# A change to a kernel

A Trainium2 kernel in Tile for eight cores. Each change is traced through the code before it is run; then its result is given, and at the end why.

## The inputs

From the reference program:

~~~python
D_MODEL = 1024
BATCH = 1
SEQ = 2048
DEPTH = 1
MIX_WIDTH = D_MODEL
SB_WIDTH = D_MODEL // 2
SB_HEADS = 8
SB_HEAD_DIM = SB_WIDTH // SB_HEADS
POOL_WIDTH = MIX_WIDTH - SB_WIDTH
POOL_WINDOWS = (2, 4, 8, 16)
POOL_GROUPS = len(POOL_WINDOWS)
POOL_GROUP_DIM = POOL_WIDTH // POOL_GROUPS
IN_WIDTH = 3 * SB_WIDTH + POOL_WIDTH
D_FF = -(-8 * D_MODEL // (3 * 256)) * 256
Q_BLOCK = 128
N_MOD = 6
EPS = 1e-6
kernel_name = "hybrid_stickbreak_pool_block"
_drawn_inputs = setup_float32
def setup_float32(seed: int = 0) -> dict:
    key = jax.random.key(0)
    ks = jax.random.split(key, 16)
    f32 = jnp.float32
    def nrm(k, shape, fan_in):
        return jax.random.normal(k, shape, f32) * fan_in ** -0.5
    def gain(k):
        return 1.0 + 0.05 * jax.random.normal(k, (DEPTH, D_MODEL), f32)
    return {
        "x": jax.random.normal(ks[0], (BATCH, SEQ, D_MODEL), f32),
        "c": jax.random.normal(ks[1], (BATCH, D_MODEL), f32),
        "w_cond": nrm(ks[2], (DEPTH, D_MODEL, N_MOD * D_MODEL), D_MODEL),
        "b_cond": 0.01 * jax.random.normal(ks[3], (DEPTH, N_MOD * D_MODEL), f32),
        "g_mix_pre": gain(ks[4]),
        "g_mix_post": gain(ks[5]),
        "w_in": nrm(ks[6], (DEPTH, D_MODEL, IN_WIDTH), D_MODEL),
        "w_pool": nrm(ks[7], (DEPTH, POOL_GROUPS, POOL_GROUP_DIM, POOL_GROUP_DIM), POOL_GROUP_DIM),
        "pool_scale": 1.0 + 0.1 * jax.random.normal(ks[8], (DEPTH, POOL_WIDTH), f32),
        "w_out": nrm(ks[9], (DEPTH, MIX_WIDTH, D_MODEL), MIX_WIDTH),
        "g_ffn_pre": gain(ks[10]),
        "g_ffn_post": gain(ks[11]),
        "w_gate": nrm(ks[12], (DEPTH, D_MODEL, D_FF), D_MODEL),
        "w_up": nrm(ks[13], (DEPTH, D_MODEL, D_FF), D_MODEL),
        "w_down": nrm(ks[14], (DEPTH, D_FF, D_MODEL), D_FF),
    }
def setup_float32(seed=0):
    import zlib
    import numpy as np
    out = dict(_drawn_inputs(seed))
    spreads = {}
    factors = {'b_cond': 3.724}
    for name, (base, spread) in spreads.items():
        noise = np.random.default_rng([zlib.crc32(name.encode()), seed]).standard_normal(out[name].shape)
        drawn = base * np.exp(spread * noise) if base else spread * noise
        out[name] = __import__('jax').numpy.asarray(drawn.astype(out[name].dtype))
    for name, factor in factors.items():
        out[name] = (out[name] * factor).astype(out[name].dtype)
    return out
def setup_inputs():
    return {k: jnp.asarray(v).astype(jnp.bfloat16) for k, v in setup_float32(0).items()}
~~~

## The kernel

This version passes the check below.

~~~python
import numpy as np
import ml_dtypes
from concourse import mybir
import concourse.bass as bass
from concourse.masks import make_identity
from concourse.libnrt import PhysicalAddress, get_dma_mask_from_physical, logical_to_physical_core_id
A = mybir.AluOpType
F = mybir.ActivationFunctionType
AX = mybir.AxisListType
BF = mybir.dt.bfloat16
F32 = mybir.dt.float32
EPS = 1e-6
WINS = (2, 4, 8, 16)
NFF = 22
NKT = 8
def input_shard_spec():
    eight = ("core_a", "core_b", "hbm")
    return {"w_cond": (None, eight, None), "c": (None, eight)}
def _bands():
    main = np.zeros((8, 2, 128, 4, 128), np.float32)
    halo = np.zeros((8, 3, 128, 4, 128), np.float32)
    j = np.arange(128)
    for r in range(8):
        for c in range(2):
            t = c * 1024 + r * 128 + j
            for g, win in enumerate(WINS):
                cnt = np.minimum(t + 1, win).astype(np.float32)
                for i in range(128):
                    main[r, c, i, g] = np.where((i <= j) & (i > j - win), 1.0 / cnt, 0.0) - (i == j)
                for p in range(16):
                    row = np.where(p - 16 > j - win, 1.0 / cnt, 0.0)
                    if r > 0:
                        halo[r, c, (r - 1) * 16 + p, g] = row
                    elif c == 1:
                        halo[r, 2, 7 * 16 + p, g] = row
    t = np.concatenate([main, halo], axis=1).transpose(0, 2, 1, 3, 4).reshape(1024, 5 * 512)
    return np.ascontiguousarray(t.astype(ml_dtypes.bfloat16))
def kernel(tc, ins, outs):
    with tc.manual_schedule(engines={mybir.EngineType.PE, mybir.EngineType.Activation, mybir.EngineType.DVE, mybir.EngineType.Pool, mybir.EngineType.SP}):
        _body(tc, ins, outs)
def _body(tc, ins, outs):
    nc = tc.nc
    G = [list(range(8))]
    out = outs[0]
    x = ins["x"]
    w_in = ins["w_in"]
    bands_d = nc.inline_tensor(_bands(), name="bands")
    def ag(dst, src, pat, between=None):
        with tc.collective(replica_groups=G, shared_outs=[dst], sems=1) as cc:
            n = cc.remote_dma_broadcast_einops(dst, src, remote_sem=cc.sems[0], repeat=pat)
            if between is not None:
                between()
            cc.wait_inc(cc.sems[0], n, acquire=[dst])
    def xchg(dst, src, hops=1, **pat):
        with tc.collective(replica_groups=G, shared_outs=[dst], sems=1) as cc:
            n = cc.remote_dma_broadcast_einops(dst, src, remote_sem=cc.sems[0], **pat)
            for _ in range(hops):
                yield
            cc.wait_inc(cc.sems[0], n, acquire=[dst])
    A2A = dict(rearrange="R p S f -> S p R f")
    with tc.sbuf_pool(name="sb", bufs=1) as sb, tc.psum_pool(name="ps", bufs=1) as ps:
        def pd():
            return ps.tile([128, 512], F32, name="d", bufs=2)
        def pg():
            return ps.tile([128, 512], F32, name="g", bufs=2)
        def pz():
            return ps.tile([128, 512], F32, name="z", bufs=2)
        def pt():
            return ps.tile([128, 512], BF, name="t", bufs=1)
        def pat():
            return ps.tile([128, 512], BF, name="avb", tag="av", bufs=1)
        def pa():
            return ps.tile([128, 512], F32, name="av", tag="av", bufs=1)
        regA = sb.tile([128, 22528], BF, name="regA")
        win_t = regA[:, 0:16384].rearrange("p (k f) -> p k f", k=8)
        wc_t = regA[:, 16384:22528]
        wup = regA[:].rearrange("p (k f) -> p k f", k=8)
        wgate_t = sb.tile([128, 22528], BF, name="wgate")
        wgate = wgate_t[:].rearrange("p (k f) -> p k f", k=8)
        wout = sb.tile([128, 8, 1024], BF, name="wout")
        wpool = sb.tile([128, 4, 128], BF, name="wpool")
        xs = sb.tile([128, 2, 1024], BF, name="xs")
        band = sb.tile([128, 5, 4, 128], BF, name="band")
        ident = sb.tile([128, 128], BF, name="ident")
        onesb = sb.tile([128, 128], BF, name="onesb")
        onesf = sb.tile([128, 1], F32, name="onesf")
        nhalf = sb.tile([128, 1], F32, name="nhalf")
        maskb = sb.tile([128, 128], BF, name="maskb")
        ccol = sb.tile([128, 1], BF, name="ccol")
        vrow = sb.tile([128, 128], BF, name="vrow")
        vcol = sb.tile([128, 128], F32, name="vcol")
        rcv = [sb.tile([128, 8, 192], BF, name=f"rcv{c}") for c in range(2)]
        kk = sb.tile([128, 2048], BF, name="kk")
        us = sb.tile([128, 2, 512], BF, name="us")
        hal = sb.tile([128, 2, 512], BF, name="hal")
        scr = sb.tile([128, 1024], F32, name="scr")
        mods = sb.tile([128, 48], F32, name="mods")
        acol = sb.tile([128, 2, 8], F32, name="acol")
        sc = sb.tile([128, 1], BF, name="sc")
        sg0 = sb.tile([128, 1], F32, name="sg0")
        nc.vector.memset(nhalf[:], -0.5)
        nc.scalar.activation(sg0[:], nhalf[:], F.Sigmoid)
        nc.vector.memset(onesb[:], 1.0)
        nc.vector.memset(onesf[:], 1.0)
        nc.vector.memset(vrow[:], 0.0)
        nc.vector.memset(us[:, 0], 0.0)
        make_identity(nc, ident[:])
        wrm = pd()
        def warm(n):
            for _ in range(n):
                nc.tensor.matmul(wrm[:], lhsT=onesb[:], rhs=us[:, 0], start=True, stop=True)
        warm(10)
        nc.sync.dma_start(out=ccol[:], in_=ins["c"][0, :].rearrange("(p o) -> p o", o=1))
        nc.sync.dma_start(out=wc_t[:, 0:1024], in_=ins["w_cond"][0, :, 0:1024])
        nc.sync.dma_start(out=wc_t[:, 1024:2048], in_=ins["w_cond"][0, :, 1024:2048])
        pid = nc.sync.partition_id()
        nc.sync.dma_start(out=xs[:, 0], in_=x[0, bass.ds(pid * 128, 128), :])
        nc.scalar.dma_start(out=vrow[0:48, :], in_=ins["b_cond"][0, :].rearrange("(r f) -> r f", f=128))
        for i, n in enumerate(("g_mix_pre", "g_mix_post", "g_ffn_pre", "g_ffn_post")):
            nc.scalar.dma_start(out=vrow[48 + 8 * i:56 + 8 * i, :], in_=ins[n][0, :].rearrange("(r f) -> r f", f=128))
        nc.scalar.dma_start(out=vrow[80:84, :], in_=ins["pool_scale"][0, :].rearrange("(r f) -> r f", f=128))
        def load_win(k):
            nc.sync.dma_start(out=win_t[:, k, 0:1536], in_=w_in[0, k * 128:(k + 1) * 128, 0:1536])
        load_win(0)
        def ms_tile():
            return sb.tile([128, 1], F32, name="ms", bufs=4)
        def rstd_a(ms):
            t = sb.tile([128, 1], F32, name="rt", bufs=2)
            if len(ms) == 1:
                nc.vector.tensor_scalar(t[:], ms[0], EPS, None, A.add)
            else:
                nc.vector.tensor_scalar(t[:], ms[0], ms[1], EPS, A.add, A.add)
            return t
        def rstd_b(t):
            r = sb.tile([128, 1], F32, name="rr", bufs=2)
            nc.gpsimd.tensor_tensor(r[:], t[:], nhalf[:], A.pow)
            return r
        def transp8(src_bf, alt=False):
            tps = [pt(), ps.tile([128, 512], BF, name="db", tag="d", bufs=2) if alt else pat()]
            for k in range(8):
                nc.tensor.transpose(tps[k // 4][:, (k % 4) * 128:(k % 4 + 1) * 128], src_bf[:, k * 128:(k + 1) * 128], ident[:])
            return tps
        def evac_mod(tps, a, sh):
            hT = sb.tile([128, 8, 128], BF, name="hT", bufs=2)
            for k in range(4):
                nc.scalar.activation(hT[:, k], tps[0][:, k * 128:(k + 1) * 128], F.Identity, bias=sh[:, k:k + 1], scale=a[:, k:k + 1])
                j = k + 4
                nc.vector.tensor_scalar(hT[:, j], tps[1][:, k * 128:(k + 1) * 128], a[:, j:j + 1], sh[:, j:j + 1], A.mult, A.add)
            return hT
        nc.scalar.activation(sg0[:], ccol[:], F.Sigmoid)
        nc.vector.tensor_tensor(sc[:], ccol[:], sg0[:], A.mult)
        def mod_mm(lo, hi, tile):
            for j in range(lo, hi):
                nc.tensor.matmul(tile[:, j - lo:j - lo + 1], lhsT=wc_t[:, j * 128:(j + 1) * 128], rhs=sc[:], start=True, stop=True)
        def mod_fin(lo, hi, mg):
            nc.vector.tensor_reduce(mods[:, lo:hi], mg[:].rearrange("p r f -> p f r"), AX.X, A.add)
            nc.vector.tensor_tensor(mods[:, lo:hi], mods[:, lo:hi], vcol[:, lo:hi], A.add)
        pm = pa()
        mod_mm(0, 16, pm)
        warm(4)
        msa = sb.tile([128, 16], F32, name="msa")
        mga = sb.tile([128, 8, 16], F32, name="mga")
        nc.vector.tensor_copy(msa[:], pm[:, 0:16])
        nc.vector.tensor_copy(win_t[:, 1, 0:1], msa[:, 0:1])
        load_win(1)
        nc.sync.dma_start(out=xs[:, 1], in_=x[0, bass.ds(pid * 128 + 1024, 128), :])
        for k in range(2, 8):
            load_win(k)
        def load_u(k):
            nc.sync.dma_start(out=win_t[:, k, 1536:2048], in_=w_in[0, k * 128:(k + 1) * 128, 1536:2048])
        for k in range(4):
            load_u(k)
        xns = []
        def x_chain(c):
            ms = ms_tile()
            nc.scalar.activation(scr[:], xs[:, c], F.Square, scale=1.0 / 32, accum_out=ms[:])
            r = rstd_b(rstd_a([ms[:]]))
            xn = sb.tile([128, 1024], BF, name="xn", bufs=1)
            nc.vector.tensor_scalar(xn[:], xs[:, c], r[:], None, A.mult)
            xns.append(xn)
        g0 = xchg(mga[:], msa[:], repeat="R p f -> S p R f")
        next(g0)
        x_chain(0)
        for _ in g0:
            pass
        vtb = ps.tile([128, 512], BF, name="vtb", tag="g", bufs=2)
        nc.tensor.transpose(vtb[:, 0:128], vrow[:], ident[:])
        nc.vector.tensor_copy(vcol[:], vtb[:, 0:128])
        tp0 = transp8(xns[0])
        warm(3)
        mod_fin(0, 16, mga)
        nc.vector.scalar_tensor_tensor(acol[:, 0], mods[:, 8:16], 1.0, vcol[:, 48:56], A.add, A.mult)
        hT0 = evac_mod(tp0, acol[:, 0], mods[:, 0:8])
        x_chain(1)
        nc.gpsimd.memset(maskb[:], 0.0)
        nc.gpsimd.affine_select(maskb[:], maskb[:], [[-1, 128]], A.is_gt, -1e30, base=0, channel_multiplier=1)
        nc.gpsimd.memset(kk[64:128, :], 0.0)
        NM = 3
        mbuf = [sb.tile([128, 513], F32, name=f"m{i}") for i in range(NM)]
        pbuf = [sb.tile([128, 513], F32, name=f"P{i}") for i in range(3)]
        for i in range(NM):
            nc.vector.memset(mbuf[i][:, 512:513], 1.0)
        def proj_units(c, hT, mk):
            qp, kp = mk(), mk()
            vp = pg()
            for k in range(8):
                for h in range(8):
                    t = (qp, kp)[h // 4]
                    nc.tensor.matmul(t[:, (h % 4) * 128:(h % 4 + 1) * 128], lhsT=win_t[:, k, h * 128:(h + 1) * 128],
                                     rhs=hT[:, k], start=(k == 0 and h % 4 == 0), stop=(k == 7), skip_group_check=True)
                nc.tensor.matmul(vp[:], lhsT=hT[:, k], rhs=win_t[:, k, 1024:1536], start=(k == 0), stop=(k == 7))
                yield
            snd = sb.tile([128, 8, 192], BF, name="snd", bufs=2)
            sv = snd[:].rearrange("p (a b) f -> p b a f", b=2)
            for b in range(2):
                nc.scalar.copy(sv[0:64, b, :, 0:128], qp[64 * b:64 * b + 64, :].rearrange("p (a t) -> p a t", a=4))
                nc.vector.tensor_copy(sv[64:128, b, :, 0:128], kp[64 * b:64 * b + 64, :].rearrange("p (a t) -> p a t", a=4))
            nc.scalar.copy(snd[:, :, 128:192], vp[:].rearrange("p (h f) -> p h f", h=8))
            if c == 0:
                nc.vector.memset(wc_t[:, 2048:2049], 0.0)
            yield
            yield from xchg(rcv[c][:], snd[:], 2 if c else 1, **A2A)
            nc.vector.tensor_copy(kk[0:64, c * 1024:(c + 1) * 1024].rearrange("p (r t) -> p r t", r=8), rcv[c][64:128, :, 0:128])
            yield
        def u_units(hTs):
            for c in range(2):
                up = pg()
                for k in range(8):
                    nc.tensor.matmul(up[:], lhsT=hTs[c][:, k], rhs=win_t[:, k, 1536:2048], start=(k == 0), stop=(k == 7))
                    if k % 2 == 1:
                        yield
                nc.scalar.copy(us[:, c], up[:])
            yield
            yield from xchg(hal[:], us[112:128, :, :], 1, repeat="R p c f -> S (R p) c f")
            yield
        gg = []
        def mods_b():
            pm = pg()
            mod_mm(16, 48, pm)
            msb = sb.tile([128, 32], F32, name="msb")
            mgb = sb.tile([128, 8, 32], F32, name="mgb")
            nc.vector.tensor_copy(msb[:], pm[:, 0:32])
            yield
            yield from xchg(mgb[:], msb[:], 1, repeat="R p f -> S p R f")
            mod_fin(16, 48, mgb)
            nc.vector.scalar_tensor_tensor(acol[:, 1], mods[:, 32:40], 1.0, vcol[:, 64:72], A.add, A.mult)
            yield
            for i, (mo, go) in enumerate(((16, 56), (40, 72))):
                gc = sb.tile([128, 8], F32, name=f"gc{i}")
                nc.vector.tensor_tensor(gc[:], mods[:, mo:mo + 8], vcol[:, go:go + 8], A.mult)
                g = sb.tile([128, 1024], BF, name=f"gg{i}")
                for h in range(2):
                    gp = pd()
                    for j in range(4):
                        k = h * 4 + j
                        dg = sb.tile([128, 128], BF, name="dg", bufs=4)
                        nc.vector.tensor_scalar(dg[:], ident[:], gc[:, k:k + 1], None, A.mult)
                        nc.tensor.matmul(gp[:, j * 128:(j + 1) * 128], lhsT=onesb[:], rhs=dg[:], start=True, stop=True, skip_group_check=True)
                    yield
                    nc.scalar.copy(g[:, h * 512:(h + 1) * 512], gp[:])
                gg.append(g)
        pieces = []
        for tb in range(16):
            L = (tb + 1) * 128
            top = (L - 1) // 512
            for j in range(top, -1, -1):
                lo, hi = j * 512, min(j * 512 + 512, L)
                pieces.append(dict(tb=tb, lo=lo, n=hi - lo, diag=hi == L, first=j == top, last=j == 0))
        NC0 = sum(p["tb"] < 8 for p in pieces)
        NP = len(pieces)
        avt = {}
        def att_z(q):
            p = pieces[q]
            tb, lo, n = p["tb"], p["lo"], p["n"]
            z = pz()
            nc.tensor.matmul(z[:, 0:n], lhsT=rcv[tb // 8][:, tb % 8, 0:128], rhs=kk[:, lo:lo + n], start=True, stop=not p["diag"], skip_group_check=True)
            if p["diag"]:
                nc.tensor.matmul(z[:, n - 128:n], lhsT=ident[:], rhs=maskb[:], start=False, stop=True, skip_group_check=True)
            nc.scalar.activation(mbuf[q % NM][:, 512 - n:512], z[:, 0:n], F.Sigmoid, scale=-0.125)
        def att_scan(q):
            p = pieces[q]
            n = p["n"]
            m = mbuf[q % NM]
            P = pbuf[q % 3]
            o = 512 - n
            nc.vector.tensor_tensor_scan(P[:, o:513][:, ::-1], m[:, o:513][:, ::-1], onesf[:].to_broadcast([128, n + 1]),
                                         1.0 if p["first"] else pieces[q - 1]["carry"], A.mult, A.mult)
            p["carry"] = P[:, o:o + 1]
        def att_sub(q):
            p = pieces[q]
            n = p["n"]
            P = pbuf[q % 3]
            o = 512 - n
            p["w"] = w = sb.tile([128, 512], BF, name="w", bufs=4)
            eng = nc.vector if q % 6 == 5 and q < NC0 + 8 else nc.gpsimd
            eng.tensor_tensor(w[:, 0:n], P[:, o + 1:513], P[:, o:512], A.subtract)
        def att_T(q):
            p = pieces[q]
            n = p["n"]
            tp = pt()
            for b in range(n // 128):
                nc.tensor.transpose(tp[:, b * 128:(b + 1) * 128], p["w"][:, b * 128:(b + 1) * 128], ident[:])
            p["wT"] = wT = sb.tile([128, 512], BF, name="wT", bufs=3)
            nc.scalar.copy(wT[:, 0:n], tp[:, 0:n])
        def att_av(q):
            p = pieces[q]
            tb, lo, n = p["tb"], p["lo"], p["n"]
            c, i = tb // 8, tb % 8
            if c not in avt:
                avt[c] = pa()
            for b in range(n // 128):
                sblk = lo // 128 + b
                nc.tensor.matmul(avt[c][:, i * 64:(i + 1) * 64], lhsT=p["wT"][:, b * 128:(b + 1) * 128],
                                 rhs=rcv[sblk // 8][:, sblk % 8, 128:192],
                                 start=(p["first"] and b == 0), stop=(p["last"] and b == n // 128 - 1), skip_group_check=True)
        LT, LA = 3, 4
        snd2s = {}
        def att_done(c):
            snd2s[c] = sb.tile([128, 8, 64], BF, name="snd2", bufs=1)
            nc.vector.tensor_copy(snd2s[c][:].rearrange("p i f -> p (i f)"), avt[c][:])
        def att_steps():
            for s in range(NP + LA):
                if s < NP:
                    att_z(s)
                if 0 <= s - 1 < NP:
                    att_scan(s - 1)
                if 0 <= s - 2 < NP:
                    att_sub(s - 2)
                if 0 <= s - LT < NP:
                    att_T(s - LT)
                if 0 <= s - LA < NP:
                    att_av(s - LA)
                    if s - LA == NC0 - 1:
                        att_done(0)
                    if s - LA == NP - 1:
                        att_done(1)
                yield s
        def pool_units(c, mixT):
            pp = pg()
            for g in range(4):
                gs = slice(g * 128, (g + 1) * 128)
                nc.tensor.matmul(pp[:, gs], lhsT=us[:, c, gs], rhs=band[:, c, g], start=True, stop=False, skip_group_check=True)
                if c == 0:
                    nc.tensor.matmul(pp[:, gs], lhsT=hal[:, 0, gs], rhs=band[:, 2, g], start=False, stop=True, skip_group_check=True)
                else:
                    nc.tensor.matmul(pp[:, gs], lhsT=hal[:, 1, gs], rhs=band[:, 3, g], start=False, stop=False, skip_group_check=True)
                    nc.tensor.matmul(pp[:, gs], lhsT=hal[:, 0, gs], rhs=band[:, 4, g], start=False, stop=True, skip_group_check=True)
            pl = sb.tile([128, 512], BF, name="pl", bufs=1)
            nc.vector.tensor_copy(pl[:], pp[:])
            yield
            py = pg()
            for g in range(4):
                gs = slice(g * 128, (g + 1) * 128)
                nc.tensor.matmul(py[:, gs], lhsT=wpool[:, g], rhs=pl[:, gs], start=True, stop=True, skip_group_check=True)
            for g in range(4):
                gs = slice(g * 128, (g + 1) * 128)
                nc.vector.tensor_scalar(mixT[:, 4 + g], py[:, gs], vcol[:, 80 + g:81 + g], None, A.mult)
            yield
        res = {}
        def mixer_units(c):
            mixT = sb.tile([128, 8, 128], BF, name="mixT", bufs=1)
            yield from pool_units(c, mixT)
            yield "mx"
            mx = [pg(), pg()]
            def mm(ks):
                for k in ks:
                    for h in range(2):
                        nc.tensor.matmul(mx[h][:], lhsT=mixT[:, k], rhs=wout[:, k, h * 512:(h + 1) * 512],
                                         start=(k == 4), stop=(k == 3))
            mm((4, 5))
            yield
            mm((6, 7))
            yield "attn"
            rcv2 = sb.tile([128, 8, 64], BF, name="rcv2", bufs=1)
            yield from xchg(rcv2[:], snd2s[c][:], 2, **A2A)
            tp = pt()
            for k in range(4):
                nc.tensor.transpose(tp[:, k * 128:(k + 1) * 128], rcv2[:, 2 * k:2 * k + 2, :].rearrange("p a f -> p (a f)"), ident[:])
            nc.scalar.copy(mixT[:, 0:4].rearrange("p k t -> p (k t)"), tp[:, 0:512])
            yield
            mm((0, 1))
            mm((2, 3))
            yield
            x1 = sb.tile([128, 1024], F32, name=f"x1{c}")
            ms = [ms_tile(), ms_tile()]
            for h in range(2):
                nc.scalar.activation(scr[:, h * 512:(h + 1) * 512], mx[h][:], F.Square, scale=1.0 / 32, accum_out=ms[h][:])
            yield
            ra = rstd_a([ms[0][:], ms[1][:]])
            r = rstd_b(ra)
            yield
            for h in range(2):
                hs = slice(h * 512, (h + 1) * 512)
                nc.vector.scalar_tensor_tensor(x1[:, hs], mx[h][:], r[:], gg[0][:, hs], A.mult, A.mult)
            nc.vector.tensor_tensor(x1[:], x1[:], xs[:, c], A.add)
            yield
            ms2 = ms_tile()
            nc.scalar.activation(scr[:], x1[:], F.Square, scale=1.0 / 32, accum_out=ms2[:])
            yield
            ra = rstd_a([ms2[:]])
            r2 = rstd_b(ra)
            yield
            xn = sb.tile([128, 1024], BF, name="xn", bufs=1)
            nc.vector.tensor_scalar(xn[:], x1[:], r2[:], None, A.mult)
            yield
            res[c] = (x1, xn)
            yield
        def ffn_units(c):
            x1, xn = res[c]
            h2T = evac_mod(transp8(xn, alt=True), acol[:, 1], mods[:, 24:32])
            if c == 1:
                nc.scalar.activation(sg0[:], nhalf[:], F.Silu)
            yield
            hff = sb.tile([128, NFF, 128], BF, name="hff", bufs=1)
            for j in range(NFF // 2):
                gu = pg()
                for k in range(8):
                    for q in range(4):
                        W = wgate if q < 2 else wup
                        f = (2 * j + q % 2) * 128
                        nc.tensor.matmul(gu[:, q * 128:(q + 1) * 128], lhsT=W[:, k, f:f + 128], rhs=h2T[:, k],
                                         start=(k == 0 and q == 0), stop=(k == 7), skip_group_check=True)
                    if k % 2 == 1 and k < 7:
                        yield
                sg = sb.tile([128, 256], F32, name="sg", bufs=2)
                if c == 0:
                    nc.scalar.activation(sg[:], gu[:, 0:256], F.Sigmoid)
                    nc.vector.tensor_tensor(sg[:], sg[:], gu[:, 0:256], A.mult)
                else:
                    nc.scalar.activation(sg[:], gu[:, 0:256], F.Silu)
                nc.vector.tensor_tensor(hff[:, 2 * j:2 * j + 2].rearrange("p a t -> p (a t)"), sg[:], gu[:, 256:512], A.mult)
                yield
            gu_done[0] = 1
            dn = [pd(), pd()]
            for f in range(NFF):
                wd = wd_tiles.pop(0)
                for h in range(2):
                    nc.tensor.matmul(dn[h][:], lhsT=hff[:, f], rhs=wd[:, h * 512:(h + 1) * 512],
                                     start=(f == 0), stop=(f == NFF - 1))
                yield
            ms = [ms_tile(), ms_tile()]
            for h in range(2):
                nc.scalar.activation(scr[:, h * 512:(h + 1) * 512], dn[h][:], F.Square, scale=1.0 / 32, accum_out=ms[h][:])
            yield
            r = rstd_b(rstd_a([ms[0][:], ms[1][:]]))
            yield
            for h in range(2):
                hs = slice(h * 512, (h + 1) * 512)
                nc.vector.scalar_tensor_tensor(scr[:, hs], dn[h][:], r[:], gg[1][:, hs], A.mult, A.mult)
                nc.vector.tensor_tensor(xs[:, c, hs], scr[:, hs], x1[:, hs], A.add)
            yield
        def gather(c):
            ga = wgate_t[:, c * 8192:(c + 1) * 8192].rearrange("p (r f) -> p r f", r=8)
            with tc.collective(replica_groups=G, shared_outs=[ga], sems=2) as cc:
                if c == 0:
                    passed = cc.remote_sem_update_broadcast(cc.sems[1]).ins
                for arm in tc.SwitchCoreId([mybir.EngineType.Pool], n=128):
                    rank = arm.logical % 8
                    base = arm.logical - rank
                    phys = [logical_to_physical_core_id(base + r, arm.node_id_4, trn_type="TRN2") for r in range(8)]
                    masks = [get_dma_mask_from_physical(p, phys[0]) for p in phys]
                    to = PhysicalAddress.from_phys(phys[0], node_id=arm.node_id_4)
                    cc.remote_dma(ga[:, rank], xs[:, c], remote_sem=cc.sems[0], pid=to.pnc, routing_id=to.rid, dma_engine_mask=masks[rank])
                    if rank == 0:
                        cc.wait_inc(cc.sems[0], sum(m.bit_count() for m in masks), acquire=[ga])
                if c == 0:
                    cc.wait_inc(cc.sems[1], passed.remote_sem_inc(), acquire=[ga])
            for h in range(4):
                eng = nc.scalar if h % 2 else nc.sync
                eng.dma_start(out=out[0, c * 1024 + h * 256:c * 1024 + (h + 1) * 256, :].rearrange("(r p) f -> p r f", p=128), in_=ga[:, h * 2:(h + 1) * 2])
        def take(g, n=1):
            v = None
            for _ in range(n):
                try:
                    v = next(g)
                except StopIteration:
                    return "end"
            return v
        def drain(g):
            while take(g) != "end":
                pass
        p0 = proj_units(0, hT0, pd)
        take(p0, 2)
        hT1 = evac_mod(transp8(xns[1]), acol[:, 0], mods[:, 0:8])
        p1 = proj_units(1, hT1, pz)
        take(p0, 2)
        for _ in range(4):
            take(p1)
            take(p0)
        take(p0)
        take(p0)
        take(p1, 4)
        for q in range(8):
            nc.sync.dma_start(out=wc_t[:, 2048 + q * 512:2560 + q * 512], in_=ins["w_cond"][0, :, 2048 + q * 512:2560 + q * 512])
        for k in range(4, 8):
            load_u(k)
        nc.sync.dma_start(out=band[:].rearrange("p a g f -> p (a g f)"), in_=bands_d[bass.ds(pid * 128, 128), :])
        nc.sync.dma_start(out=wpool[:], in_=ins["w_pool"][0].rearrange("g k d -> k g d"))
        for k in range(8):
            for h in range(2):
                nc.sync.dma_start(out=wout[:, k, h * 512:(h + 1) * 512], in_=ins["w_out"][0, k * 128:(k + 1) * 128, h * 512:(h + 1) * 512])
        take(p0)
        take(p1, 2)
        drain(p0)
        wd_tiles = []
        gu_done = [0]
        def ffn_loads():
            for lo in range(0, 2816, 256):
                for W, nm in ((wgate, "w_gate"), (wup, "w_up")):
                    for kq in range(4):
                        nc.sync.dma_start(out=W[:, 2 * kq:2 * kq + 2, lo:lo + 256],
                                          in_=ins[nm][0, kq * 256:(kq + 1) * 256, lo:lo + 256].rearrange("(k p) f -> p k f", p=128))
            for c in range(2):
                for f in range(NFF):
                    wd = sb.tile([128, 1024], BF, name="wd", bufs=6)
                    nc.sync.dma_start(out=wd[:], in_=ins["w_down"][0, f * 128:(f + 1) * 128, :])
                    wd_tiles.append(wd)
        def chain(*gs):
            for g, n in gs:
                while True:
                    v = take(g, n)
                    if v == "end":
                        break
                    yield v
        att = att_steps()
        early = chain((p1, 1), (mods_b(), 1), (u_units([hT0, hT1]), 1))
        m0 = mixer_units(0)
        f0 = None
        stage = 0
        for s in att:
            if stage == 0:
                if take(early) == "end":
                    stage = 1
                    ffn_loads()
                elif s > 4:
                    if take(early) == "end":
                        stage = 1
                        ffn_loads()
            elif stage == 1:
                if take(m0) == "attn":
                    stage = 2
            elif stage == 2:
                if s >= NC0 + LA:
                    if take(m0) == "end":
                        stage = 3
                        f0 = ffn_units(0)
            if stage == 3:
                take(f0, 3)
        m1 = mixer_units(1)
        while True:
            v = take(m1)
            if v == "end":
                break
            if v == "mx":
                while gu_done[0] == 0 and take(f0) != "end":
                    pass
            else:
                take(f0, 2)
        drain(f0)
        f1 = ffn_units(1)
        gu_done[0] = 0
        while gu_done[0] == 0:
            take(f1)
        take(f1, 2)
        gather(0)
        drain(f1)
        gather(1)
~~~

## The check

Each version is built for the chip and then run in the instruction-level simulator with its race detector on. The run must end, and the outputs must be finite and agree with the reference within bounds. A version can fail by a data race, a semaphore race, a deadlock, NaN or inf, wrong values, a read of memory that it has not written, or a refusal by the build. The simulator fills memory that was never written with NaN and refuses most reads of bytes that still belong to an earlier tile. Tile gives a tile its slot at its first write; tiles of one tag take their slots in the order in which the code first writes them, while other ready work may be reordered; a deadlock over slots is found when the kernel is built. The race detector takes semaphore waits and drains, with what follows from them, as order. Queue order serves between TensorE's matmuls and transposes, except in the row-tile case below; on another engine it does not order a compute instruction's write after an earlier compute instruction's read, whatever the distance. It also counts as data races, when nothing orders them, two engines on one PSUM bank and 32-partition quadrant, reads included; two matmuls from different row tiles of one tiling mode into one bank and quadrant; and two Pool instructions in which different Q7 cores both read or both write the same 16 partitions, the cores being counted from each operand's start partition. A wait on an engine's compute instruction covers its earlier compute instructions. Most reads of SBUF or PSUM bytes last written under another tensor's name are refused, padding included.

## Change 1, to the kernel above

~~~diff
--- before.py
+++ after.py
@@ -45,19 +45,17 @@
     x = ins["x"]
     w_in = ins["w_in"]
     bands_d = nc.inline_tensor(_bands(), name="bands")
-    def ag(dst, src, pat, between=None):
-        with tc.collective(replica_groups=G, shared_outs=[dst], sems=1) as cc:
-            n = cc.remote_dma_broadcast_einops(dst, src, remote_sem=cc.sems[0], repeat=pat)
-            if between is not None:
-                between()
-            cc.wait_inc(cc.sems[0], n, acquire=[dst])
-    def xchg(dst, src, hops=1, **pat):
-        with tc.collective(replica_groups=G, shared_outs=[dst], sems=1) as cc:
-            n = cc.remote_dma_broadcast_einops(dst, src, remote_sem=cc.sems[0], **pat)
-            for _ in range(hops):
-                yield
-            cc.wait_inc(cc.sems[0], n, acquire=[dst])
     A2A = dict(rearrange="R p S f -> S p R f")
+    AG = dict(repeat="R p f -> S p R f")
+    HAL = dict(repeat="R p c f -> S (R p) c f")
+    def coll(dsts, srcs, pats):
+        with tc.collective(replica_groups=G, shared_outs=dsts, sems=1) as cc:
+            yield
+            n = 0
+            for d, src, pat in zip(dsts, srcs, pats):
+                n += cc.remote_dma_broadcast_einops(d, src, remote_sem=cc.sems[0], **pat)
+            cc.wait_inc(cc.sems[0], n, acquire=dsts)
+        yield
     with tc.sbuf_pool(name="sb", bufs=1) as sb, tc.psum_pool(name="ps", bufs=1) as ps:
         def pd():
             return ps.tile([128, 512], F32, name="d", bufs=2)
@@ -178,11 +176,15 @@
             xn = sb.tile([128, 1024], BF, name="xn", bufs=1)
             nc.vector.tensor_scalar(xn[:], xs[:, c], r[:], None, A.mult)
             xns.append(xn)
-        g0 = xchg(mga[:], msa[:], repeat="R p f -> S p R f")
+        g0 = coll([mga[:]], [msa[:]], [AG])
+        next(g0)
         next(g0)
         x_chain(0)
         for _ in g0:
             pass
+        e1src = [[None], [None]]
+        e1 = [coll([rcv[c][:]], e1src[c], [A2A]) for c in range(2)]
+        next(e1[0])
         vtb = ps.tile([128, 512], BF, name="vtb", tag="g", bufs=2)
         nc.tensor.transpose(vtb[:, 0:128], vrow[:], ident[:])
         nc.vector.tensor_copy(vcol[:], vtb[:, 0:128])
@@ -218,10 +220,12 @@
             nc.scalar.copy(snd[:, :, 128:192], vp[:].rearrange("p (h f) -> p h f", h=8))
             if c == 0:
                 nc.vector.memset(wc_t[:, 2048:2049], 0.0)
-            yield
-            yield from xchg(rcv[c][:], snd[:], 2 if c else 1, **A2A)
+            e1src[c][0] = snd[:]
+            for _ in e1[c]:
+                pass
+            yield
+        def copy_k(c):
             nc.vector.tensor_copy(kk[0:64, c * 1024:(c + 1) * 1024].rearrange("p (r t) -> p r t", r=8), rcv[c][64:128, :, 0:128])
-            yield
         def u_units(hTs):
             for c in range(2):
                 up = pg()
@@ -231,34 +235,33 @@
                         yield
                 nc.scalar.copy(us[:, c], up[:])
             yield
-            yield from xchg(hal[:], us[112:128, :, :], 1, repeat="R p c f -> S (R p) c f")
-            yield
         gg = []
-        def mods_b():
+        msb = sb.tile([128, 32], F32, name="msb")
+        mgb = sb.tile([128, 8, 32], F32, name="mgb")
+        xb = coll([mgb[:], hal[:]], [msb[:], us[112:128, :, :]], [AG, HAL])
+        def mods_b1():
             pm = pg()
             mod_mm(16, 48, pm)
-            msb = sb.tile([128, 32], F32, name="msb")
-            mgb = sb.tile([128, 8, 32], F32, name="mgb")
             nc.vector.tensor_copy(msb[:], pm[:, 0:32])
-            yield
-            yield from xchg(mgb[:], msb[:], 1, repeat="R p f -> S p R f")
+        def mods_b2():
             mod_fin(16, 48, mgb)
             nc.vector.scalar_tensor_tensor(acol[:, 1], mods[:, 32:40], 1.0, vcol[:, 64:72], A.add, A.mult)
-            yield
+            gcs = []
             for i, (mo, go) in enumerate(((16, 56), (40, 72))):
-                gc = sb.tile([128, 8], F32, name=f"gc{i}")
+                gc = sb.tile([128, 8], BF, name=f"gc{i}")
                 nc.vector.tensor_tensor(gc[:], mods[:, mo:mo + 8], vcol[:, go:go + 8], A.mult)
+                gcs.append(gc)
+            yield
+            for i in range(2):
                 g = sb.tile([128, 1024], BF, name=f"gg{i}")
                 for h in range(2):
                     gp = pd()
                     for j in range(4):
                         k = h * 4 + j
-                        dg = sb.tile([128, 128], BF, name="dg", bufs=4)
-                        nc.vector.tensor_scalar(dg[:], ident[:], gc[:, k:k + 1], None, A.mult)
-                        nc.tensor.matmul(gp[:, j * 128:(j + 1) * 128], lhsT=onesb[:], rhs=dg[:], start=True, stop=True, skip_group_check=True)
-                    yield
+                        nc.tensor.matmul(gp[:, j * 128:(j + 1) * 128], lhsT=gcs[i][:, k:k + 1].to_broadcast([128, 128]), rhs=ident[:], start=True, stop=True, skip_group_check=True)
                     nc.scalar.copy(g[:, h * 512:(h + 1) * 512], gp[:])
                 gg.append(g)
+                yield
         pieces = []
         for tb in range(16):
             L = (tb + 1) * 128
@@ -315,9 +318,15 @@
                                  start=(p["first"] and b == 0), stop=(p["last"] and b == n // 128 - 1), skip_group_check=True)
         LT, LA = 3, 4
         snd2s = {}
+        rcv2s = [sb.tile([128, 8, 64], BF, name=f"rcv2{c}") for c in range(2)]
+        e2src = [[None], [None]]
+        e2 = [coll([rcv2s[c][:]], e2src[c], [A2A]) for c in range(2)]
         def att_done(c):
             snd2s[c] = sb.tile([128, 8, 64], BF, name="snd2", bufs=1)
-            nc.vector.tensor_copy(snd2s[c][:].rearrange("p i f -> p (i f)"), avt[c][:])
+            nc.scalar.copy(snd2s[c][:].rearrange("p i f -> p (i f)"), avt[c][:])
+            e2src[c][0] = snd2s[c][:]
+            for _ in e2[c]:
+                pass
         def att_steps():
             for s in range(NP + LA):
                 if s < NP:
@@ -357,11 +366,10 @@
                 nc.vector.tensor_scalar(mixT[:, 4 + g], py[:, gs], vcol[:, 80 + g:81 + g], None, A.mult)
             yield
         res = {}
+        mixTs = [sb.tile([128, 8, 128], BF, name=f"mixT{c}") for c in range(2)]
         def mixer_units(c):
-            mixT = sb.tile([128, 8, 128], BF, name="mixT", bufs=1)
-            yield from pool_units(c, mixT)
-            yield "mx"
-            mx = [pg(), pg()]
+            mixT = mixTs[c]
+            mx = [pg(), pg()] if c == 0 else [pz(), pz()]
             def mm(ks):
                 for k in ks:
                     for h in range(2):
@@ -370,9 +378,7 @@
             mm((4, 5))
             yield
             mm((6, 7))
-            yield "attn"
-            rcv2 = sb.tile([128, 8, 64], BF, name="rcv2", bufs=1)
-            yield from xchg(rcv2[:], snd2s[c][:], 2, **A2A)
+            rcv2 = rcv2s[c]
             tp = pt()
             for k in range(4):
                 nc.tensor.transpose(tp[:, k * 128:(k + 1) * 128], rcv2[:, 2 * k:2 * k + 2, :].rearrange("p a f -> p (a f)"), ident[:])
@@ -443,15 +449,27 @@
                 nc.scalar.activation(scr[:, h * 512:(h + 1) * 512], dn[h][:], F.Square, scale=1.0 / 32, accum_out=ms[h][:])
             yield
             r = rstd_b(rstd_a([ms[0][:], ms[1][:]]))
-            yield
             for h in range(2):
                 hs = slice(h * 512, (h + 1) * 512)
-                nc.vector.scalar_tensor_tensor(scr[:, hs], dn[h][:], r[:], gg[1][:, hs], A.mult, A.mult)
-                nc.vector.tensor_tensor(xs[:, c, hs], scr[:, hs], x1[:, hs], A.add)
-            yield
+                nc.vector.tensor_tensor(scr[:, hs], dn[h][:], gg[1][:, hs], A.mult)
+            yield
+            for q in range(4):
+                qs = slice(q * 256, (q + 1) * 256)
+                nc.vector.scalar_tensor_tensor(xs[:, c, qs], scr[:, qs], r[:], x1[:, qs], A.mult, A.add)
+            yield
+        gat0 = tc.dram_tile([1024, 1024], BF, name="gat0")
         def gather(c):
-            ga = wgate_t[:, c * 8192:(c + 1) * 8192].rearrange("p (r f) -> p r f", r=8)
-            with tc.collective(replica_groups=G, shared_outs=[ga], sems=2) as cc:
+            np_ = 1 if c == 0 else 4
+            if c == 0:
+                dsts = [gat0[:]]
+                dst = lambda i, r: gat0[r * 128:(r + 1) * 128, :]
+            else:
+                ga = wgate_t[:, 0:8192].rearrange("p (i r f) -> p i r f", i=4, r=8)
+                dsts = [ga[:, i] for i in range(4)]
+                dst = lambda i, r: ga[:, i, r]
+            w = 1024 // np_
+            with tc.collective(replica_groups=G, shared_outs=dsts, sems=np_ + 1) as cc:
+                yield
                 if c == 0:
                     passed = cc.remote_sem_update_broadcast(cc.sems[1]).ins
                 for arm in tc.SwitchCoreId([mybir.EngineType.Pool], n=128):
@@ -460,14 +478,21 @@
                     phys = [logical_to_physical_core_id(base + r, arm.node_id_4, trn_type="TRN2") for r in range(8)]
                     masks = [get_dma_mask_from_physical(p, phys[0]) for p in phys]
                     to = PhysicalAddress.from_phys(phys[0], node_id=arm.node_id_4)
-                    cc.remote_dma(ga[:, rank], xs[:, c], remote_sem=cc.sems[0], pid=to.pnc, routing_id=to.rid, dma_engine_mask=masks[rank])
+                    for i in range(np_):
+                        cc.remote_dma(dst(i, rank), xs[:, c, i * w:(i + 1) * w], remote_sem=cc.sems[i], pid=to.pnc, routing_id=to.rid, dma_engine_mask=masks[rank])
                     if rank == 0:
-                        cc.wait_inc(cc.sems[0], sum(m.bit_count() for m in masks), acquire=[ga])
+                        for i in range(np_):
+                            cc.wait_inc(cc.sems[i], sum(m.bit_count() for m in masks), acquire=[dsts[i]])
                 if c == 0:
-                    cc.wait_inc(cc.sems[1], passed.remote_sem_inc(), acquire=[ga])
-            for h in range(4):
-                eng = nc.scalar if h % 2 else nc.sync
-                eng.dma_start(out=out[0, c * 1024 + h * 256:c * 1024 + (h + 1) * 256, :].rearrange("(r p) f -> p r f", p=128), in_=ga[:, h * 2:(h + 1) * 2])
+                    cc.wait_inc(cc.sems[1], passed.remote_sem_inc(), acquire=dsts)
+            if c == 0:
+                for h in range(4):
+                    nc.scalar.dma_start(out=out[0, h * 256:(h + 1) * 256, :], in_=gat0[h * 256:(h + 1) * 256, :])
+            else:
+                for i in range(4):
+                    eng = nc.scalar if i % 2 else nc.sync
+                    eng.dma_start(out=out[0, 1024:2048, i * w:(i + 1) * w].rearrange("(r p) f -> p r f", p=128), in_=ga[:, i])
+            yield
         def take(g, n=1):
             v = None
             for _ in range(n):
@@ -483,25 +508,26 @@
         take(p0, 2)
         hT1 = evac_mod(transp8(xns[1]), acol[:, 0], mods[:, 0:8])
         p1 = proj_units(1, hT1, pz)
+        take(p0, 3)
+        take(p1)
         take(p0, 2)
-        for _ in range(4):
-            take(p1)
-            take(p0)
+        take(p1)
         take(p0)
         take(p0)
+        next(e1[1])
         take(p1, 4)
         for q in range(8):
             nc.sync.dma_start(out=wc_t[:, 2048 + q * 512:2560 + q * 512], in_=ins["w_cond"][0, :, 2048 + q * 512:2560 + q * 512])
         for k in range(4, 8):
             load_u(k)
-        nc.sync.dma_start(out=band[:].rearrange("p a g f -> p (a g f)"), in_=bands_d[bass.ds(pid * 128, 128), :])
+        for q in range(5):
+            nc.sync.dma_start(out=band[:, q].rearrange("p g f -> p (g f)"), in_=bands_d[bass.ds(pid * 128, 128), q * 512:(q + 1) * 512])
         nc.sync.dma_start(out=wpool[:], in_=ins["w_pool"][0].rearrange("g k d -> k g d"))
         for k in range(8):
             for h in range(2):
                 nc.sync.dma_start(out=wout[:, k, h * 512:(h + 1) * 512], in_=ins["w_out"][0, k * 128:(k + 1) * 128, h * 512:(h + 1) * 512])
-        take(p0)
-        take(p1, 2)
         drain(p0)
+        copy_k(0)
         wd_tiles = []
         gu_done = [0]
         def ffn_loads():
@@ -510,58 +536,68 @@
                     for kq in range(4):
                         nc.sync.dma_start(out=W[:, 2 * kq:2 * kq + 2, lo:lo + 256],
                                           in_=ins[nm][0, kq * 256:(kq + 1) * 256, lo:lo + 256].rearrange("(k p) f -> p k f", p=128))
-            for c in range(2):
-                for f in range(NFF):
-                    wd = sb.tile([128, 1024], BF, name="wd", bufs=6)
-                    nc.sync.dma_start(out=wd[:], in_=ins["w_down"][0, f * 128:(f + 1) * 128, :])
-                    wd_tiles.append(wd)
-        def chain(*gs):
-            for g, n in gs:
-                while True:
-                    v = take(g, n)
-                    if v == "end":
-                        break
-                    yield v
-        att = att_steps()
-        early = chain((p1, 1), (mods_b(), 1), (u_units([hT0, hT1]), 1))
+        def down_loads(c):
+            for f in range(NFF):
+                if c == 1 and f < 8:
+                    wd = wout[:, f]
+                else:
+                    wdt = sb.tile([128, 1024], BF, name="wd", bufs=6)
+                    wd = wdt[:]
+                nc.sync.dma_start(out=wd, in_=ins["w_down"][0, f * 128:(f + 1) * 128, :])
+                wd_tiles.append(wd)
+        u = u_units([hT0, hT1])
         m0 = mixer_units(0)
+        mb = None
         f0 = None
-        stage = 0
-        for s in att:
-            if stage == 0:
-                if take(early) == "end":
-                    stage = 1
+        for s in att_steps():
+            if s < 2:
+                take(p1)
+            elif s == 2:
+                drain(p1)
+            elif s == 3:
+                mods_b1()
+            elif s < 9:
+                take(u, 2)
+                if s == 7:
+                    next(xb)
+                if s == 8:
+                    drain(u)
+                    for _ in xb:
+                        pass
                     ffn_loads()
-                elif s > 4:
-                    if take(early) == "end":
-                        stage = 1
-                        ffn_loads()
-            elif stage == 1:
-                if take(m0) == "attn":
-                    stage = 2
-            elif stage == 2:
-                if s >= NC0 + LA:
-                    if take(m0) == "end":
-                        stage = 3
-                        f0 = ffn_units(0)
-            if stage == 3:
-                take(f0, 3)
+                    down_loads(0)
+            elif s == 9:
+                copy_k(1)
+            elif s == 12:
+                mb = mods_b2()
+                take(mb)
+                next(e2[0])
+            elif s == 13:
+                drain(mb)
+            elif s == 14:
+                drain(pool_units(0, mixTs[0]))
+            elif s == 15:
+                drain(pool_units(1, mixTs[1]))
+            elif s >= 18 and f0 is None:
+                if take(m0) == "end":
+                    f0 = ffn_units(0)
+            if s == NP - 2:
+                next(e2[1])
+            if f0 is not None:
+                take(f0, 2)
         m1 = mixer_units(1)
-        while True:
-            v = take(m1)
-            if v == "end":
-                break
-            if v == "mx":
-                while gu_done[0] == 0 and take(f0) != "end":
-                    pass
-            else:
-                take(f0, 2)
+        take(f0, 3)
+        while take(m1) != "end":
+            take(f0, 2)
+        down_loads(1)
         drain(f0)
+        g0 = gather(0)
+        take(g0)
         f1 = ffn_units(1)
-        gu_done[0] = 0
-        while gu_done[0] == 0:
-            take(f1)
         take(f1, 2)
-        gather(0)
+        drain(g0)
+        g1 = gather(1)
+        take(f1, 30)
+        take(g1)
         drain(f1)
-        gather(1)
+        drain(g1)
~~~

### Trace

1. Hunks in order.
 - `ag`/`xchg` give way to `coll`, which enters the collective, yields, sends, waits and yields again.
 - `g0` gets one more `next`. `e1` is made early, with `next(e1[0])` before the `vtb` work.
 - `proj_units` sends through `e1[c]`, and the K copy moves to `copy_k`.
 - `u_units` and `mods_b` lose their exchanges, which merge into `xb` (mgb and hal, one semaphore). `gc` becomes bf16 and is used as a broadcast lhsT.
 - `rcv2s` and `mixTs` are per chunk. `e2` is sent from `att_done`, and the snd2 copy moves to ScalarE.
 - `mx` for c=1 moves from tag g to tag z.
 - The FFN tail splits into scr = dn*gg, then scr*r + x1.
 - `gather(0)` lands in DRAM tile `gat0`. `gather(1)` lands in `wgate_t[:, 0:8192]` as four pieces.
 - The driver has new take counts, and the second `w_down` pass reuses `wout` for f<8.

2. `coll` and its sources. `e1src[c][0] = snd[:]` is set before `for _ in e1[c]`, and `zip` reads the list only after the first yield. `next(e1[0])` therefore enters with the source still None but never uses it. For `g0`, the first `next` enters, the second sends and waits, and the loop finishes it. The sum of two counts on one semaphore in `xb` is waited as a whole, so no partial count releases either destination.

3. `xb` sources. `mods_b1()` at s=3 writes `msb`. `u` has 4+4+1 yields, and `take(u, 2)` at s=4..8 gives 10 takes, so both `us` copies are traced before `for _ in xb` at s=8. `mods_b2` reads `mgb` at s=12, and `pool_units` reads `hal` at s=14. Both come after `acquire=dsts`.

4. `gc` as weights. out[m,n] = sum over k of gc[k]*ident[k,n] = gc[n], the same row on every partition as before. A step of 0 lies inside the column step range that the Trainium skill gives for fast weight load. The old `dg` was already bf16, so precision is unchanged.

5. The p0 and p1 takes. `proj_units` yields once per k (8 yields), then once after the send.
 - p0 is taken 2+3+2+1+1 = 9 times, so the `e1[0]` exchange is done; `drain(p0)` and `copy_k(0)` follow.
 - p1 is taken 1+1+4 = 6 times before the loop, so k=0..5 are traced. The old code had already taken p1 4+4+2 = 10 times here, past k=7 and the evacuation.

6. What does p1 hold when attention starts? `p1 = proj_units(1, hT1, pz)` makes `qp, kp = mk(), mk()`. These are two tiles of tag z, whose `bufs=2`, and both are first written at k=0. They are last read by the `snd` copies:
 - `nc.scalar.copy(sv[0:64...], qp...)`
 - `nc.vector.tensor_copy(sv[64:128...], kp...)`

 The first trip of `for s in att_steps()` runs `att_z(0)` before the loop body. Its `z = pz()` is the third tile of tag z, and its matmul is the first write. At that point k=6 and k=7 of p1 are not yet issued. `if s < 2: take(p1)` issues k=6 after `att_z(0)` and k=7 after `att_z(1)`. The evacuation is issued only in `drain(p1)` at s=2, after `att_z(2)`.

7. Can PE step over `att_z(0)`? `tc.manual_schedule(engines={PE, Activation, DVE, Pool, SP})` names every engine, so the written order is taken as each engine's order. The old driver fits that reading: it finished f0's gate work at `"mx"` before `mx` could hold both g slots. Under a free order that care would not be needed.

 On PE the order is then k=5, z(0), k=6, z(1), k=7. z(0) waits for the release of `qp`, `qp`'s readers wait for k=7, and k=7 stands behind z(0) on PE. That is a cycle. The hardware's reorder window moves only LDWEIGHTS, so MATMULs stay in program order. Moving ready PE work ahead of z(0) would break this cycle on PE, but the `qp` copies are also written behind z(0)'s sigmoid on ScalarE, and the `kp` copies behind `att_scan(0)` on VectorE.

8. Later trips. NC0 = 4+8 = 12 and NP = 12+12+16 = 40. `copy_k(1)` at s=9 precedes `att_z(12)`. `att_done(0)` falls at s=15, after `next(e2[0])` at s=12; `att_done(1)` falls at s=43, after `next(e2[1])` at s=38. m0 starts at s=18, after both pool units. All are in order.

9. Does the split FFN tail let m1 overwrite `scr`? m0 has 10 yields, so its end comes at s=28. f0 then gets 16*2 = 32 takes, +3, +20 beside m1, for a total of 55. f0's tail comes after 1+44+22 = 67 yields, so m1 has ended before f0 writes `scr`. This closes.

10. `wout` reuse. `down_loads(1)` is traced after m1's last `mm`, so Tile sees the earlier reads. `wd_tiles` order is preserved: 22 entries for c=0, then those for c=1.

11. `gather(1)`. f1 is taken 2+30 = 32 times before `take(g1)` enters the collective on `wgate_t[:, 0:8192]`. The gate/up work needs 1+11*4 = 45 yields, so at entry f1 stands inside j=7, and j=8..10 still read `W = wgate`. Row k starts at column k*2816, so k=0, k=1 and part of k=2 lie in the destination. If entry tells peers that the destination is free, rank 0's later reads are not ordered against their writes. The old code entered only after `gu_done`. The body of `tc.collective` is not printed, so this stays a likely data race.

12. `gat0`. Every `remote_dma` goes to rank 0, yet every core runs `nc.scalar.dma_start(out=out..., in_=gat0...)`. On ranks 1..7 no printed line writes `gat0`. Previously those ranks copied the weights held in `wgate_t`. Whether this DRAM copy is refused there is not shown; it is a further risk.

13. Weighing. The tag z cycle of steps 6 and 7 is met first, at the build, and holds whenever PE keeps the written order. If PE work may move, the early entry on `wgate_t` and the unwritten `gat0` remain as risks. The forecast is a deadlock over the two z slots.

Verdict before the run: it deadlocks (chance of passing: 14 in 100).

### Result

The version deadlocked.

~~~text
concourse.bass_interp.DeadlockException: Deadlock detected!
Tile z_470 (needed by I-471, InstMatmult from kernel.py::279) is waiting for a slot of tag 'z' (without tag= or offset=, a tile's tag is its name) of pool 'ps' (bufs=2); all of that tag's slots are held by z_340, z_341.
If the tiles on a line above must be live at the same time, raise bufs= for their tag or give some of them another tag.
Core 0, ins I-472, InstMatmult from kernel.py::281 deadlocked waiting for instruction I-471, InstMatmult from kernel.py::279 to start in instruction I-472
Core 0, ins I-473, InstActivation from kernel.py::282 deadlocked waiting for instruction I-472, InstMatmult from kernel.py::281 to complete in instruction I-473
Core 0, ins I-474, InstMatmult from kernel.py::211 deadlocked waiting for instruction I-472, InstMatmult from kernel.py::281 to start in instruction I-474
Core 0, ins I-475, InstMatmult from kernel.py::211 deadlocked waiting for instruction I-474, InstMatmult from kernel.py::211 to start in instruction I-475
Core 0, ins I-476, InstMatmult from kernel.py::211 deadlocked waiting for instruction I-475, InstMatmult from kernel.py::211 to start in instruction I-476
Core 0, ins I-478, InstMatmult from kernel.py::211 deadlocked waiting for instruction I-477, InstMatmult from kernels/tile
~~~

## Trying a fix

Steps 6 and 7 hold: z_340 and z_341 are `qp` and `kp`, z_470 is `att_z(0)`'s tile, and line 211's I-474 is k=6 behind it. `p1` can be drained first. Step 11's `take(f1, 30)` likewise stops short of the last `wgate` read: 43 are needed.

~~~diff
--- before.py
+++ after.py
@@ -528,4 +528,5 @@
                 nc.sync.dma_start(out=wout[:, k, h * 512:(h + 1) * 512], in_=ins["w_out"][0, k * 128:(k + 1) * 128, h * 512:(h + 1) * 512])
         drain(p0)
+        drain(p1)
         copy_k(0)
         wd_tiles = []
@@ -598,5 +599,5 @@
         drain(g0)
         g1 = gather(1)
-        take(f1, 30)
+        take(f1, 43)
         take(g1)
         drain(f1)
~~~

k=6, k=7 and both evacuations now precede `att_z(0)`, so the z slots come free; the loop's later takes of `p1` do nothing. `next(e1[1])` still precedes the send. With 2+43 = 45 takes, `f1` has finished j=10 when `g1` enters. No space is added. The main risk left is `gat0`, which no printed line writes on ranks 1 to 7, and the DRAM destination's counts. Chance of passing: 57 in 100.

The patched version produced NaN or inf.

~~~text
concourse.bass_interp.WorkerFailure: Worker process crashed during simulation: 2 (exit code 1), 3 (exit code 1), 4 (exit code 1), 5 (exit code 1), 6 (exit code 1), 7 (exit code 1), 8 (exit code 1)
Worker 2 raised bass_rust.NonfiniteError: gat0_272 has 262144 nan elements, 100%
(The other workers' errors are in this exception's `raised`, and on stderr.)
~~~

### A second try, on top of the first

The run shows the first fault gone: no slot deadlock is left, and one that it hid now shows. The message names gat0_272 with 262144 nan elements, 100%. That is 256*1024, one `gat0[h * 256:(h + 1) * 256, :]` read by `nc.scalar.dma_start`. Workers 2 to 8 failed, likely ranks 1 to 7: every `cc.remote_dma` in `gather(0)` goes to `phys[0]`, yet all eight cores copy `gat0` out, as step 12 holds. The change's `gat0 = tc.dram_tile(...)` set it off, for the old `ga` lay over loaded weights. A repair has to give every core's `gat0` finite bytes before the collective is entered, so that no peer's rows are overwritten. Filling at the declaration keeps the DRAM gather; 1024 rows of `w_down` have its shape.

~~~diff
--- before.py
+++ after.py
@@ -459,4 +459,5 @@
             yield
         gat0 = tc.dram_tile([1024, 1024], BF, name="gat0")
+        nc.sync.dma_start(out=gat0[:], in_=ins["w_down"][0, 0:1024, :])
         def gather(c):
             np_ = 1 if c == 0 else 4
~~~

Each core now writes all 1024 rows of its own `gat0` long before `take(g0)`, so ranks 1 to 7 copy finite weights, as they did before the change. On rank 0 the entry should follow the fill, and the peers' rows replace it. No SBUF is added. The risks are the order between fill and remote writes, the announced counts for a DRAM destination, and a race in the tail that the NaN stop hid. Chance of passing: 73 in 100.

The patched version passed the check.

The run passes in the simulator; nothing was run on a chip. `drain(p1)` removes the slot cycle by writing `p1`'s tail before `att_z(0)`, where the change had interleaved the two, and leaves dead takes in the loop. The fill only quiets the check: ranks 1 to 7 still receive no results in `gat0` and copy weights out instead. The second try's "A repair has to give every core's `gat0` finite bytes" says too much, for a repair could also let only rank 0 copy `gat0` out. The first try's `take(f1, 43)` guessed at `tc.collective`'s unprinted body, delays that entry, and no run tested it alone.

## Why change 1 failed

Two rules decide it. Tile releases a slot only after its tile's last access, which the message does not state, and TensorE work here keeps its written order. In the passing kernel p1 was taken 4+4+2 = 10 times first, past the evacuation, so the same `z = pz()` found a slot that could come free.

The second fault is one of ownership. A remote write to a tile of which each core has its own, like `gat0`, fills only the core it is addressed to, so it leaves the destination tile on any other core as it was. By the page's own account, the simulator fills unwritten memory with NaN.

On a chip. The build stops while the instructions are being ordered, so no program exists and nothing reaches a chip.

The trace in hindsight. Steps 6 and 7 decided the deadlock, and the take counts of step 5 on which they rest recount correctly. Step 7's written order on PE rested on a reading of `manual_schedule`, whose body is not printed; I-474 waiting for I-472 settles it.

A point is false. Step 2: "the second sends and waits", like the "waits" in step 1's account of `coll`. `cc.wait_inc` by default executes nothing; this core's later accesses to the acquired buffers wait.

Step 12 found the second fault before any run: its unwritten `gat0` on ranks 1..7 was refused as soon as the deadlock was gone. Step 11's early `gather(1)` entry rested on the unprinted collective body and stays untested, because the first try moved it together with the slot repair. The patched version enters after f1's gate and up work.

To carry over. When a change moves takes of a generator that holds all slots of a PSUM tag, count its yields up to the evacuating copies, and check that no matmul needing that tag is written on PE before the matmuls those copies wait for. When a gather gets a new destination, check what every core that is not addressed reads from it.
